# A change to a kernel

A Trainium2 kernel in raw Bass. Each change is traced through the code before it is run; then its result is given, and at the end why.

## The inputs

From the reference program:

~~~python
D_MODEL = 1024
BATCH = 1
SEQ = 1024
DEPTH = 2
N_A = max(1, DEPTH // 2)
N_B = DEPTH - N_A
D_CONV = D_MODEL
CONV_K = 3
N_HEADS = 16
HEAD_DIM = D_MODEL // N_HEADS
D_ATTN = N_HEADS * HEAD_DIM
Q_BLOCK = 128
EPS = 1e-6
DEPTH_2 = 1
HEAD_DIM_2 = 64
SWA_HEADS = 8
SWA_KV_HEADS = 2
SWA_GROUP = SWA_HEADS // SWA_KV_HEADS
WINDOW = 128
DIFF_HEADS = 4
DIFF_VDIM = 2 * HEAD_DIM_2
BLOCK = 128
D_FF = 2816
CONV_WIDTH = 3
RMS_EPS = 1e-6
NEG_INF = -1e30
SWA_Q = SWA_HEADS * HEAD_DIM_2
SWA_KV = SWA_KV_HEADS * HEAD_DIM_2
DIFF_QK = DIFF_HEADS * 2 * HEAD_DIM_2
DIFF_V = DIFF_HEADS * DIFF_VDIM
IN_COLS = SWA_Q + 2 * SWA_KV + 2 * DIFF_QK + DIFF_V + 2 * D_MODEL
_drawn_inputs = setup_inputs
def setup_inputs(seed=0):
    out = dict(first_inputs(seed))
    for name, value in second_inputs(seed + 1).items():
        if name != "x":
            out[name + "_2"] = value
    return out
def setup_inputs(seed=0):
    import zlib
    import numpy as np
    out = dict(_drawn_inputs(seed))
    spreads = {}
    factors = {'a_mod_b': 3.803,
     'a_norm_g': 3.612,
     'kv_mod_b': 8.0,
     'kv_norm_g': 8.0,
     'b_mod_b': 8.0,
     'b_norm_g': 8.0,
     'final_norm_g': 2.803,
     'norm1_g_2': 8.0,
     'swa_sinks_2': 200.0,
     'diff_subln_g_2': 45.981,
     'norm2_g_2': 8.0,
     'conv_b_2': 25.121,
     'final_g_2': 22.742}
    for name, (base, spread) in spreads.items():
        noise = np.random.default_rng([zlib.crc32(name.encode()), seed]).standard_normal(out[name].shape)
        drawn = base * np.exp(spread * noise) if base else spread * noise
        out[name] = __import__('jax').numpy.asarray(drawn.astype(out[name].dtype))
    for name, factor in factors.items():
        out[name] = (out[name] * factor).astype(out[name].dtype)
    return out
~~~

## The kernel

This version passes the check below. Parts that the changes do not touch are left out, as marked.

~~~python
from contextlib import ExitStack
import numpy as np
import concourse.bass as bass
from concourse import mybir
F32 = mybir.dt.float32
F32R = mybir.dt.float32r
ALU = mybir.AluOpType
ACT = mybir.ActivationFunctionType
AX_X = mybir.AxisListType.X
P = 128
T = 1024
D = 1024
KC = D // P
HALF = T // 2
NQ = HALF // P
NT = T // P
DH = 64
# ... lines 18 to 27 left out
QSCALE = DH ** -0.5
# ... lines 29 to 33 left out
MODS = [("a_mod_w", 0, 0), ("a_mod_w", 1, 0), ("a_mod_w", 2, 0), ("kv_mod_w", 0, 0), ("kv_mod_w", 1, 0),
# ... lines 35 to 67 left out
U_IN2 = U_BOUT + 2 * KC
# ... lines 69 to 86 left out
SEVENS = {U_IN2: 15, U_FFN: FC - 2}
LAST_IN2 = SEVENS[U_IN2] - 1
# ... lines 89 to 94 left out
QK = 4
P1, P2, P6, P5, P7, P4, P3 = range(7)
# ... lines 97 to 126 left out
SWA_STEPS = 2 * SWA_HEADS
# ... lines 128 to 132 left out
PAIRS, PROBS = 3, 3
# ... lines 134 to 183 left out
        before = [used[b] for b in takes if used[b] is not None]
# ... lines 185 to 191 left out
def program(nc, a, out, known):
    names = {}
    ctx = ExitStack()
    with ctx:
        def sem(name):
            return ctx.enter_context(nc.semaphore(name))
        base = -(-nc.sbuf_base // 64) * 64
        KIB = 1024
        AT_X, AT_A, AT_B = base, base + 32 * KIB, base + 96 * KIB
# ... lines 201 to 203 left out
        def at(name, offset, shape, dt=F32):
            return nc.alloc_sbuf_tensor_at(name, [P] + shape, dt, offset=offset)
# ... lines 206 to 211 left out
        M = [at(f"M{i}", AT_M + 4 * KIB * i, [T]) for i in range(5)]
# ... lines 213 to 245 left out
        keys = [[at(f"keys{n}{part}", place + 4 * part * KIB * (2 if n == 2 else 1), [T], F32R) for part in range(2)]
                for n, place in enumerate((AT_X, AT_X + 8 * KIB, AT_W + 8 * KIB))]
        vals = [at("vals0", AT_X + 16 * KIB, [T]), at("vals1", AT_X + 20 * KIB, [T]),
# ... lines 249 to 252 left out
        pair = [(prob[3], vals[1]), (prob[0], prob[1]), (prob[2], vals[3])]
# ... lines 254 to 263 left out
        PS = ctx.enter_context(nc.psum_tensor("PS", [P, 8, HALF], F32))
# ... lines 265 to 271 left out
        k2_dram = scratch("k2_dram", [2, D, T])
        va_dram = scratch("va_dram", [P, T])
# ... lines 274 to 309 left out
        def seven_sum(which):
            return X[:, {P5: 0, P6: 1, P7: 4, P3: 5}[which], HALF:T]
# ... lines 312 to 315 left out
        def seven_weight(q, i, which, part):
            if which < 2:
                return w_first[:, which, part, :]
            if which == P3:
                return Xr[:, 2 + part, HALF:T]
            if which == P7 and q == U_IN2 and i == LAST_IN2:
                return Xr[:, part, HALF:T]
            return Xr[:, {P6: 0, P5: 4, P7: 6, P4: 2}[which] + part, 0:HALF]
        def token_sum(which, c):
            return opBf[:, {P5: 0, P7: 0, P6: 0, P4: 1}[which], (QK if which == P6 else 0) + c,
                        slice(0, HALF) if which in (P5, P4) else slice(HALF, T)]
        def token_part(which, part, c):
            lower, upper = slice(0, HALF), slice(HALF, T)
            if which == P1:
                return opA[:, part, c, lower]
            if which in (P2, P3):
                return opA[:, part, QK + c, lower if which == P2 else upper]
            if part:
                return opB[:, {P5: 0, P7: 0, P6: 0, P4: 1}[which], (QK if which == P6 else 0) + c,
                           lower if which in (P5, P4) else upper]
            return {P6: opB[:, 1, c, upper], P5: opB[:, 1, QK + c, upper],
                    P7: opA[:, 0, c, upper], P4: opA[:, 1, c, upper]}[which]
        def seven_bank(i, which):
            return (0 if i % 2 else 4) + {P1: 0, P6: 0, P7: 0, P2: 1, P5: 2, P3: 2, P4: 3}[which]
# ... lines 340 to 359 left out
            if hf == 0:
                return opB[:, part, k, 0:HALF] if g == 2 else opA[:, part, k, g * HALF:(g + 1) * HALF]
            return (opB[:, part, k, HALF:T], opA[:, part, k, 0:HALF], opA[:, part, min(k + 2, KC - 1), HALF:T])[g]
        def split_at(q, i):
            u0 = QUADS[q]
            return [u0 + i + 2] * (i + 2 < 2 * KC) + [q + i - 13] * (i >= 13)
        def sq_slot(n, j):
            if n in ("fin1", "n1"):
                return opBf[:, 1, j % 2, HALF:T]
            return squares[:, j % 2, HALF:T]
        def banks(b):
            return PS[:, b:b + 2, :].rearrange("p b t -> p (b t)")
        pe_done, act_done, dve_done, pool_done = sem("pe_done"), sem("act_done"), sem("dve_done"), sem("pool_done")
        lam_in = sem("lam_in")
        vec_in = [sem(f"vec_in{s}") for s in range(2)]
        first_mod_in = [[sem(f"first_mod_in{g}_{kc}") for kc in range(KC)] for g in range(FIRST_MODS)]
        x_in = [sem(f"x_in{tb}") for tb in range(NT)]
        w_in = [sem(f"w_in{s}") for s in range(2)]
        mod_in = [sem(f"mod_in{s}") for s in range(2)]
        x_out = sem("x_out")
        x_back = [sem(f"x_back{j}") for j in range(KC)]
        stored = [sem(f"stored{s}") for s in range(2)]
        v_stored = [sem(f"v_stored{s}") for s in range(2)]
        head_in = [sem(f"head_in{s}") for s in range(2)]
# ... lines 384 to 389 stand in the diff
        x_half = [sem(f"x_half{hf}") for hf in range(2)]
        seven_in = [sem(f"seven_in{s}") for s in range(2)]
        in2_stored = [sem(f"in2_stored{row}") for row in range(2)]
        rstd_out, rstd_in, gates_in = sem("rstd_out"), sem("rstd_in"), sem("gates_in")
        gates_late = sem("gates_late")
        z_stored = [sem(f"z_stored{s}") for s in range(2)]
        z_chunk = [sem(f"z_chunk{k}") for k in range(KC)]
        z_group = {(0, 1): sem("z_group_a"), (0, 2): sem("z_group_b"), (1, 0): sem("z_group_c"), (1, 2): sem("z_group_d")}
        total = {}
        def now(s):
            return total.get(id(s), 0)
        def step(s, *name, by=1):
            total[id(s)] = now(s) + by
            if name:
                names[name] = now(s)
        def at(*name):
            return known.get(name, 0)
        def split_by(u):
            return dve_done if u in SPLIT_BY_DVE else pool_done
        def reader(u):
            if u < U_AOUT:
                return act_done if u % 4 in (0, 3) else dve_done
            if u >= U_FFN:
                return act_done if u % 2 == 0 else dve_done
            on_act = (range(U_KV + KC, U_QZ), range(U_QZ + KC, U_BOUT), range(U_IN2 + 13, U_BRANCH))
            return act_done if any(u in r for r in on_act) else dve_done
        def col(rows, name):
            at0 = 0
            for t, rs in enumerate((ROWS0, ROWS1, ROWS2)):
                at0 = t * P
                for n, many in rs:
                    if n == name:
                        return at0
                    at0 += many
            raise KeyError(name)
        C = {n: col(None, n) for rs in (ROWS0, ROWS1, ROWS2) for n, _ in rs}
        EPS_COL, SILU_C, GS, SINK, LAM = 0, 1, 17, 25, 33
        LAMS, SUBG, NSINK, MX, RS, RI, QS = 37, 38, 39, 47, 63, 79, 95
        block = ctx.enter_context(nc.Block())
        ROW_PLACES = (2, 3, 4, 0)
        MISC_FREE = {"kv": "a"}
        def row_bank(tb):
            return 0 if tb == 6 else 4 if tb == 7 else 4 + 2 * (tb % 2)
        def source(u):
            name, col0, row0, chunks, _ = UNITS[u]
            if name == "branch":
                return [(a["w_branch_swa_2"][0], col0, 0, 4, 0), (a["w_branch_diff_2"][0], col0, 0, 4, 4)]
            w = a[name]
# ... lines 438 to 450 stand in the diff
                if q == 1:
                    sp.wait_ge(pe_done, at("seven", U_IN2, LAST_IN2, P3))
                elif q < 3:
                    sp.wait_ge(pe_done, at("sec_S", 4 * q + 7, 0))
                else:
                    former, fm = diff_map(q - 3)
# ... lines 457 to 472 stand in the diff
                sp.dma_start(vals[2 * (j % 2)][:], vd_dram[j]).then_inc(v_in[j % 2], 16)
                step(v_in[j % 2], "v_in", "diff", j, by=16)
            def queries(c):
                for e in range(2):
                    for part in range(2):
                        sp.dma_start(opA[part * DH:(part + 1) * DH, e, c, :].bitcast(F32),
                                     q2_dram[part, c * P + e * DH:c * P + (e + 1) * DH, :]).then_inc(q_in[c], 16)
                        step(q_in[c], "q_in", c, by=16)
            def query_half(c, e, hf):
                t = slice(hf * HALF, (hf + 1) * HALF)
                for part in range(2):
                    sp.dma_start(opA[part * DH:(part + 1) * DH, e, c, t].bitcast(F32),
                                 q2_dram[part, c * P + e * DH:c * P + (e + 1) * DH, t]).then_inc(q_half[c][hf], 16)
                    step(q_half[c][hf], "q_half", c, hf, by=16)
            def branch_weights(n):
                u = U_BRANCH + n
                for w, col0, row0, chunks, k0 in source(u):
                    src = w[row0:row0 + chunks * P, col0:col0 + P].rearrange("(k p) n -> p k n", p=P)
                    sp.dma_start(branch_raw(n)[:, k0:k0 + chunks, :], src).then_inc(w_in[u % 2], 16)
                    step(w_in[u % 2], "w_in", u, by=16)
            sp.wait_ge(in2_stored[0], at("in2_stored", U_IN2 + 16))
            sp.wait_ge(in2_stored[1], at("in2_stored", U_IN2 + 17))
            sp.wait_ge(pe_done, at("seven", U_IN2, LAST_IN2, P1))
            for c in range(4):
                for e in range(2):
                    query_half(c, e, 0)
            sp.wait_ge(pe_done, at("seven", U_IN2, LAST_IN2, P7))
            sp.wait_ge(dve_done, at("seven_w", U_IN2, LAST_IN2, P3))
            query_half(0, 0, 1)
            swa_keys_values(0)
            sp.wait_ge(pe_done, at("seven", U_IN2, LAST_IN2, P4))
# ... lines 504 to 507 left out
            sp.wait_ge(pe_done, at("seven", U_IN2, LAST_IN2, P3))
# ... lines 509 to 515 left out
            for row in range(2):
                sp.wait_ge(in2_stored[row], at("in2_stored", in2_unit(LAST_IN2, row)))
            for n in range(2):
                branch_weights(n)
            for n in EARLY_GATES:
                sp.dma_start(gates[:, n, :], gate_dram[n]).then_inc(gates_in, 16)
                step(gates_in, "gates_in", by=16)
# ... lines 523 to 543 left out
        def stick_pe(pe):
# ... lines 545 to 576 left out
            def values(n, part):
# ... lines 578 to 589 left out
                for kb in range(i + 1)[slice(middle, None) if part else slice(0, middle)]:
                    cols_of = slice(P if kb == i else 0, 2 * P)
                    ins = pe.matmul(PS[:, o, q0 + cols_of.start:q0 + 2 * P], head_v[s][:, kb * P:(kb + 1) * P],
                                    a_T[i // 2][kb // NQ][:, kb % NQ, cols_of],
                                    start=(h % 2 == 0 and i in (1, NT - 1) and kb == 0), stop=(h % 2 == 1 and kb == i),
                                    skip_group_check=True)
                if part:
                    ins.then_inc(pe_done, 1)
                    step(pe_done, "stick_v", n)
            pe.wait_ge(reader(U_BOUT - 1), at("free", U_BOUT - 1))
            pe.wait_ge(reader(U_BOUT - 2), at("free", U_BOUT - 2))
            pe.wait_ge(act_done, at("v_hi", U_QZ - 1))
            for n in range(STICK_ITEMS + VALUE_LAG + 1):
                if n < STICK_ITEMS:
                    scores(n)
                if n > VALUE_LAG:
                    part = (n - VALUE_LAG) % 2 == 0
                    values(n - VALUE_LAG - part, part)
                if 0 <= n - TURN_LAG < STICK_ITEMS:
                    turn(n - TURN_LAG)
        def piece_width(x, p):
            return HALF if x < SWA_STEPS else (min(NQ * p + NQ, diff_item(x)[1] + 1) - NQ * p) * P
        def turn_bank(c):
            return 4 + c % 2
        def copy_slot(x, p):
            return aT[:, COPY_PLACE[x, p] % 4, 0:piece_width(x, p)]
        def second_pe(pe):
            def swa_scores(x):
                n, hf = divmod(x, 2)
# ... lines 619 to 625 stand in the diff
                    i = NQ * hf + b
                    pieces = [(0, (i - 1) * P, 2 * P)] if i else [(0, 0, P), (P, 0, P)]
                    for at0, k0, width in pieces:
                        dst = PS[:, 2 * (x % 2) + b // 2, (b % 2) * 2 * P + at0:(b % 2) * 2 * P + at0 + width]
                        for part in range(2):
                            ins = pe.matmul(dst, opA[:, n % 2, n // 2, i * P:(i + 1) * P],
                                            keys[n // 4][part][:, k0:k0 + width], start=(part == 0), stop=(part == 1))
                ins.then_inc(pe_done, 1)
                step(pe_done, "sec_S", x, 0)
            def diff_scores(x, m):
                j, i = diff_item(x)
                q = 2 * j + 1 - m
                if m and (x - SWA_STEPS) % NT == 0:
                    pe.wait_ge(q_in[(4 + j)], at("q_in", 4 + j))
                if (x - SWA_STEPS) % NT in (0, NQ):
                    pe.wait_ge(k_in[key_slot(q)][(x - SWA_STEPS) % NT // NQ], at("k_in", "diff", q, (x - SWA_STEPS) % NT // NQ))
                if DIFF_FORMER[x] is not None:
                    pe.wait_ge(dve_done, at("sec_p", DIFF_FORMER[x], m))
                else:
                    pe.wait_ge(dve_done, at("sec_p", SWA_STEPS - 1, 0))
                for k0 in range(0, (i + 1) * P, HALF):
                    width = min(HALF, (i + 1) * P - k0)
                    for part in range(2):
                        ins = pe.matmul(PS[:, 2 * m + DIFF_BANK[x] + k0 // HALF, 0:width],
                                        opA[:, m, 4 + j, i * P:(i + 1) * P],
                                        keys[key_slot(q)][part][:, k0:k0 + width], start=(part == 0), stop=(part == 1))
# ... lines 652 to 658 left out
            def turn(x):
                pe.wait_ge(dve_done, at("sec_n", x))
                for p in range(second_pieces(x)):
                    c = PLACE[x, p]
                    src = prob[x % PROBS] if x < SWA_STEPS else pair[(x - SWA_STEPS) % PAIRS][0]
                    turn_free(c)
                    for kb in range(piece_width(x, p) // P):
                        ins = pe.transpose(PS[:, turn_bank(c), kb * P:(kb + 1) * P],
                                           src[:, (NQ * p + kb) * P:(NQ * p + kb + 1) * P], ident[:])
                    ins.then_inc(pe_done, 1)
                    step(pe_done, "sec_T", c)
            def swa_values(x):
                n, hf = divmod(x, 2)
                if x % 8 == 0:
                    pe.wait_ge(v_in[x // 8], at("v_in", "swa", x // 8))
                    pe.wait_ge(pool_done, at("val_zero", x // 8))
                if x % 4 < 2 and x >= 4:
                    pe.wait_ge(dve_done, at("swa_out", x // 4 - 1, hf))
                for p in range(2):
                    pe.wait_ge(act_done, at("sec_aT", x, p))
                    for b in (2 * p, 2 * p + 1):
                        i = NQ * hf + b
                        for w in range(0 if i else 1, 2):
                            kb, c = i - 1 + w, 2 * b + w - 4 * p
                            first = n % 2 == 0 and b == 0 and w == (0 if i else 1)
                            ins = pe.matmul(PS[:, 6 + hf, b * P:(b + 1) * P],
                                            vals[2 * (n // 4) + n % 2][:, kb * P:(kb + 1) * P],
# ... lines 686 to 689 left out
            def diff_values(x):
                j, i = diff_item(x)
                h = 2 * j + i // NQ
                if (x - SWA_STEPS) % NT == 0:
                    pe.wait_ge(v_in[j % 2], at("v_in", "diff", j))
# ... lines 695 to 699 left out
                for p in range(second_pieces(x)):
                    pe.wait_ge(act_done, at("sec_aT", x, p))
                    for c in range(piece_width(x, p) // P):
                        kb = NQ * p + c
                        ins = pe.matmul(PS[:, 6 + i // NQ, (i % NQ) * P:(i % NQ + 1) * P],
                                        vals[2 * (j % 2)][:, kb * P:(kb + 1) * P],
# ... lines 706 to 732 left out
            for t in range(SECOND_STEPS):
                x = turned_at(t)
                if x == 0:
                    pe.wait_ge(dve_done, at("block", U_IN2, LAST_IN2, 0, 1))
# ... lines 737 to 756 left out
        def stick_act(act):
            for n in range(STICK_ITEMS + OUT_LAG + 1):
# ... lines 759 to 771 left out
                if 0 <= m < STICK_ITEMS:
                    for p in range(stick_item(m)[1] // NQ + 1):
# ... lines 774 to 778 left out
                        dst = a_T[stick_item(m)[1] // 2][p][:, 0:len(kbs), m % 2 * P:m % 2 * P + P]
                        src = PS[:, 4 + c % 2, 0:len(kbs) * P].rearrange("p (k q) -> p k q", q=P)
                        act.activation(dst, src, ACT.Copy).then_inc(act_done, 1)
# ... lines 782 to 890 left out
        def second_dve(dve):
            def swa_probs(x):
# ... lines 893 to 898 left out
                else:
                    dve.wait_ge(pool_done, at("seven_sum", U_IN2, LAST_IN2, P3))
                    for row in range(2):
                        dve.wait_ge(act_done, at("in2_used", in2_unit(LAST_IN2, row)))
                for b in range(NQ):
                    k = slice(b * 2 * P, (b + 1) * 2 * P)
# ... lines 905 to 976 left out
            def swa_low(x):
                n, hf = divmod(x, 2)
                j, t = n // 2, slice(hf * HALF, (hf + 1) * HALF)
# ... lines 980 to 1010 left out
        def _(sp):
            def vectors(t, rs):
                r = 0
                for n, many in rs:
# ... lines 1015 to 1018 left out
                    step(vec_in[min(t, 1)], "vec_in", min(t, 1), by=16)
                    r += many
            def first_mod(g, ks):
                name, part, _ = MODS[g]
                for kc in ks:
                    sp.dma_start(first_mods[g][:, kc, :], a[name][0, kc * P:(kc + 1) * P, part * D:(part + 1) * D]).then_inc(first_mod_in[g][kc], 16)
                    step(first_mod_in[g][kc], "first_mod_in", g, kc, by=16)
            def first_weights(u):
                for w, col0, row0, chunks, k0 in source(u):
                    src = w[row0:row0 + chunks * P, col0:col0 + P].rearrange("(k p) n -> p k n", p=P)
                    sp.dma_start(w_raw[:, u % 2, k0:k0 + chunks, :], src).then_inc(w_in[u % 2], 16)
                    step(w_in[u % 2], "w_in", u, by=16)
            vectors(0, ROWS0)
            for tb in range(NT):
                sp.dma_start(x_rows[:, tb, :], a["x"][0, tb * P:(tb + 1) * P, :]).then_inc(x_in[tb], 16)
                step(x_in[tb], "x_in", tb, by=16)
# ... lines 1035 to 1040 left out
            step(vec_in[1], "vec_in", 1, by=16)
            sp.dma_start(lam_rows[:, 0:256], a["diff_lambda_2"].rearrange("o f d -> o (f d)").to_broadcast([P, 256])).then_inc(lam_in, 16)
            step(lam_in, "lam_in", by=16)
            def mod_loads(pieces):
                for n in pieces:
# ... lines 1046 to 1058 left out
                    step(mod_in[n % 2], "mod_in", n, by=16)
            def weights(u):
                if not (u < 2 or u - 2 in NO_UNIT):
                    sp.wait_ge(split_by(u - 2), at("split", u - 2))
                for n, (w, col0, row0, chunks, k0) in enumerate(source(u)):
                    src = w[row0:row0 + chunks * P, col0:col0 + P].rearrange("(k p) n -> p k n", p=P)
                    sp.dma_start(w_raw[:, u % 2, k0:k0 + chunks, :], src).then_inc(w_in[u % 2], 16)
                    step(w_in[u % 2], "w_in", u, by=16)
            def spill(n):
                sp.wait_ge(dve_done, at("x_free", n))
                sp.dma_start(x_dram, X[:].rearrange("p k t -> p (k t)")).then_inc(x_out, 16)
                step(x_out, "x_out", n, by=16)
            def reload(n):
# ... lines 1072 to 1076 left out
                for j in range(KC):
                    sp.dma_start(X[:, j, :], x_dram[:, j * T:(j + 1) * T]).then_inc(x_back[j], 16)
                    step(x_back[j], "x_back", n, j, by=16)
            def head_loads(h):
# ... lines 1081 to 1087 left out
                rows = slice(h * DH, (h + 1) * DH)
                key = f"head_in{s}"
                hi_at = slice(DH * (h % 2), DH * (h % 2) + DH)
                lo_at = slice(DH * (1 - h % 2), DH * (1 - h % 2) + DH)
                sp.dma_start(hin[hi_at, s, 0, :].bitcast(F32), k_dram[0, rows, :]).then_inc(head_in[h % 2], 16)
                step(head_in[h % 2], "head_in", h, by=16)
                sp.dma_start(hin[lo_at, s, 0, :].bitcast(F32), k_dram[1, rows, :]).then_inc(head_in[h % 2], 16)
                step(head_in[h % 2], "head_in", h, by=16)
                for part in range(2):
                    for place in (hi_at, lo_at):
                        sp.dma_start(hin[place, s, 1 + part, :].bitcast(F32), q_dram[part, rows, :]).then_inc(head_in[h % 2], 16)
                        step(head_in[h % 2], "head_in", h, by=16)
                if h >= 2:
                    sp.wait_ge(pe_done, at("stick_v", NT * (h - 1) - 1))
                parts_of = "p (b s d) -> p b s d"
                sp.dma_start(head_v[s][:].rearrange(parts_of, b=NT, s=2)[:, :, s, :],
                             v_dram[h // 2].rearrange(parts_of, b=NT, s=2)[:, :, s, :]).then_inc(value_in[h % 2], 16)
                step(value_in[h % 2], "value_in", h, by=16)
            def spill_half(q, hf):
                t = slice(hf * HALF, (hf + 1) * HALF)
                sp.wait_ge(dve_done, at("x_new", "n2" if q == U_FFN else "fin1", KC - 1, hf))
                sp.dma_start(x3_dram[:, :, t], X[:, :, t]).then_inc(x_half[hf], 16)
                step(x_half[hf], "x_half", q, hf, by=16)
            def reload_half_spilled(q, j):
                for hf in range(2):
                    sp.wait_ge(x_half[hf], at("x_half", q, hf))
                if q == U_FFN:
                    sp.wait_ge(pe_done, at("seven", q, SEVENS[q] - 1, P3))
# ... lines 1116 to 1118 left out
                step(x_back[j], "x_back", 2 if q == U_FFN else 1, j, by=16)
            def spill_rstd():
# ... lines 1121 to 1123 left out
                step(rstd_out, "rstd_out", by=16)
            def reload_rstd():
# ... lines 1126 to 1128 left out
                step(rstd_in, "rstd_in", by=16)
            def seven_load(q, i):
# ... lines 1131 to 1135 left out
                else:
                    sp.wait_ge(dve_done, at("seven_w", q, i - 2, P4 if i > 2 else P2))
                    sp.wait_ge(pool_done, at("seven_sum", q, i - 2, P3))
                for row in range(2):
                    src = seven_columns(q, i, row)
                    sp.dma_start((w_raw, w_odd)[i % 2][:, row], src.rearrange("(k p) n -> p k n", p=P)).then_inc(seven_in[i % 2], 16)
                    step(seven_in[i % 2], "seven_in", q, i, by=16)
            def z_load(hf, g, k):
                f = FGROUPS[g][0] + k
                sp.wait_ge(z_stored[f % 2], at("z_stored", f))
                if (hf, g) == (0, 0):
                    sp.wait_ge(pe_done, at("seven", U_FFN, SEVENS[U_FFN] - 1, P1 if k < QK else P2))
# ... lines 1148 to 1151 left out
                else:
                    sp.wait_ge(pe_done, at("seven", U_FFN, SEVENS[U_FFN] - 1, P3))
# ... lines 1154 to 1157 left out
                for part in range(2):
                    sp.dma_start(z_operand(hf, g, part, k).bitcast(F32), z_dram[f, part, :, hf * HALF:(hf + 1) * HALF]).then_inc(loaded, 16)
                    step(loaded, "z_in", hf, g, k, by=16)
            def row_gains():
                sp.wait_ge(pe_done, at("unit", down_unit(0, 1, KC - 1), 0))
                for e in range(2):
                    src = a["final_g_2"][e * HALF:(e + 1) * HALF].rearrange("(o d) -> o d", o=1)
                    sp.dma_start(g_rows[:, e, HALF:T], src.to_broadcast([P, HALF])).then_inc(g_in, 16)
                    step(g_in, "g_in", by=16)
# ... lines 1167 to 1170 left out
            for u in range(2, len(UNITS)):
# ... lines 1172 to 1200 left out
                if u == U_BRANCH + 5:
                    sp.wait_ge(pe_done, at("unit", U_BRANCH + 1, 1))
                    for n in LATE_GATES:
                        sp.dma_start(gates[:, n, :], gate_dram[n]).then_inc(gates_late, 16)
                        step(gates_late, "gates_late", by=16)
                if u in (U_IN2, U_FFN):
                    spill_half(u, 0)
                if u == U_DOWN:
# ... lines 1209 to 1211 left out
                    sp.wait_ge(dve_done, at("seven_w", U_FFN, SEVENS[U_FFN] - 2, P4))
                    sp.wait_ge(pool_done, at("seven_sum", U_FFN, SEVENS[U_FFN] - 2, P3))
# ... lines 1214 to 1240 left out
            for tb in range(NT):
                sp.wait_ge(dve_done, at("row_out", tb))
                sp.dma_start(out[0, tb * P:(tb + 1) * P, :], M[ROW_PLACES[tb % 4]][:]).then_inc(row_gone[tb % 4], 16)
                step(row_gone[tb % 4], "row_gone", tb, by=16)
# ... lines 1245 to 1247 left out
        def _(pool):
# ... lines 1249 to 1264 left out
            for n in range(SWA_HEADS):
                rows = slice(DH * (n % 2), DH * (n % 2) + DH)
                pool.wait_ge(pool_done, now(pool_done))
                pool.memset(small[rows, QS + n // 2:QS + n // 2 + 1], -QSCALE * 2.0 ** (n + 1)).then_inc(pool_done, 1)
                step(pool_done, "q_scales")
            def split(u):
# ... lines 1271 to 1276 left out
                if u in (U_DOWN, U_DOWN + 1):
                    pool.wait_ge(pe_done, at("seven", U_FFN, SEVENS[U_FFN] - 1, (P1, P2)[u - U_DOWN]))
                    pool.wait_ge(dve_done, at("seven_w", U_FFN, SEVENS[U_FFN] - 1, P4))
# ... lines 1280 to 1295 left out
            def stick_consts():
# ... lines 1297 to 1316 left out
                for e in range(2):
                    other = head_v[e][:].rearrange("p (b s d) -> p b s d", b=NT, s=2)[:, :, 1 - e, :]
                    pool.wait_ge(pool_done, now(pool_done))
                    pool.memset(other, 0.0).then_inc(pool_done, 1)
                    step(pool_done, "head_zero")
            def stick_pool():
                def finish(j, hf):
                    t = slice(hf * HALF, (hf + 1) * HALF)
# ... lines 1325 to 1344 left out
                        finish(e // NT // 2, stick_item(e)[1] // NQ)
            def second_pool():
                far = -MASKED * 512
                for hf in range(2):
                    w = bias[:, hf, :].rearrange("p (b k) -> p b k", b=NQ)
                    pool.wait_ge(pe_done, at("seven", U_IN2, LAST_IN2 - 1, P7))
                    pool.wait_ge(pool_done, now(pool_done))
                    pool.iota(w, pattern=[[0, NQ], [-1, 2 * P]], base=P, channel_multiplier=1,
                              allow_small_or_imprecise_dtypes=True).then_inc(pool_done, 1)
                    step(pool_done)
                    pool.wait_ge(pool_done, now(pool_done))
                    pool.affine_select(out=w, in_=w, compare_op=ALU.is_ge, fill=far, base=P,
                                       pattern=[[0, NQ], [-1, 2 * P]], channel_multiplier=1).then_inc(pool_done, 1)
                    step(pool_done)
                    pool.wait_ge(pool_done, now(pool_done))
                    pool.affine_select(out=w, in_=w, compare_op=ALU.is_gt, fill=far, base=0,
                                       pattern=[[0, NQ], [1, 2 * P]], channel_multiplier=-1).then_inc(pool_done, 1)
                    step(pool_done)
                pool.wait_ge(pool_done, now(pool_done))
                pool.memset(bias[:, 0, 0:P], far).then_inc(pool_done, 1)
                step(pool_done)
                names[("bias_s",)] = now(pool_done)
                for g in range(2):
                    if g:
                        pool.wait_ge(pe_done, at("seven", U_IN2, LAST_IN2, P3))
# ... lines 1370 to 1380 stand in the diff
                pool.iota(row, pattern=[[-1, T]], base=T - P, channel_multiplier=1,
                          allow_small_or_imprecise_dtypes=True).then_inc(pool_done, 1)
                step(pool_done)
                pool.wait_ge(pool_done, now(pool_done))
                pool.affine_select(out=row, in_=row, compare_op=ALU.is_ge, fill=far,
                                   base=T - P, pattern=[[-1, T]], channel_multiplier=1).then_inc(pool_done, 1)
                step(pool_done, "bias_d")
                def own_scale(x):
                    j, i = diff_item(x)
                    h = 2 * j + i // NQ
                    s0 = small[:, RS + x % 4 * 4:RS + x % 4 * 4 + 1]
                    pool.wait_ge(act_done, at("sec_e", x, 0))
                    pool.wait_ge(pool_done, now(pool_done))
                    pool.tensor_scalar(diff_diag[:, i, :], eps_of[:], s0, s0, ALU.mult, ALU.mult).then_inc(pool_done, 1)
                    step(pool_done, "sec_gd", x)
                def square_eps(h):
                    pool.wait_ge(act_done, at("sec_sq", h))
                    pool.wait_ge(pool_done, now(pool_done))
                    squares_of = half_tile(h)[:, 0, :].rearrange("p (b q) -> p b q", b=NQ)
                    pool.tensor_tensor(squares_of, squares_of,
                                       diff_diag[:, NQ * (h % 2):NQ * (h % 2) + NQ, :], ALU.add).then_inc(pool_done, 1)
                    step(pool_done, "sec_sq_eps", h)
                def low(h):
                    j, hf = divmod(h, 2)
                    t = slice(hf * HALF, (hf + 1) * HALF)
# ... lines 1406 to 1430 left out
            def weight_sums(q, i):
                a11, a12, a21, a22 = (seven_raw(i, r, k) for r in range(2) for k in range(2))
                for which, in0, in1, op in ((P5, a21, a22, ALU.add), (P6, seven_sum(P5), a11, ALU.subtract),
                                            (P7, a11, a21, ALU.subtract), (P3, a12, seven_sum(P6), ALU.subtract)):
                    pool.wait_ge(seven_in[i % 2], at("seven_in", q, i))
                    if i:
                        pool.wait_ge(dve_done, at("seven_w", q, i - 1, which))
# ... lines 1438 to 1457 left out
        def _(pe):
# ... lines 1459 to 1531 left out
            def sevens(q, i):
                def products(which, start, stop):
                    pe.wait_ge(dve_done, at("seven_w", q, i, which))
                    if i == 0 and which in (P5, P6, P7, P4):
# ... lines 1536 to 1542 left out
                    step(pe_done, "seven", q, i, which)
# ... lines 1544 to 1573 left out
                products(P7, False, True)
                products(P4, True, True)
                pe.wait_ge(dve_done, at("block", q, i, 1, 1))
                products(P3, False, True)
# ... lines 1578 to 1741 left out
        def _(act):
            def act_norm(n, hf):
                t = slice(hf * HALF, (hf + 1) * HALF)
# ... lines 1745 to 1782 left out
            def store_v(u, x, dst):
                act.wait_ge(act_done, at("v_hi", u))
                act.dma_start(dst, vplain[:, u % 2, 0, :]).then_inc(v_stored[u % 2], 16)
                step(v_stored[u % 2], "v_stored", u, by=16)
# ... lines 1787 to 1847 left out
            def square(n, j, hf):
                t = slice(hf * HALF, (hf + 1) * HALF)
                slot = (M[0] if j % 2 == 0 else M[2])[:, t] if n == "a" else sq_slot(n, j)
# ... lines 1851 to 1859 left out
                act.activation(slot, X[:, j, t], ACT.Square).then_inc(act_done, 1)
# ... lines 1861 to 1911 left out
            def weight_high(q, i, which):
# ... lines 1913 to 1918 left out
                if i:
                    act.wait_ge(pe_done, at("seven", q, i - 1, which))
                elif which < 2:
                    act.wait_ge(pe_done, at("unit", q + 3, 1))
                else:
                    act.wait_ge(x_half[which == P3], at("x_half", q, int(which == P3)))
                    act.wait_ge(dve_done, at("xn", NORM_OF[q], 2 * KC - 1))
                if (q, i, which) == (U_IN2, LAST_IN2, P7):
                    act.wait_ge(dve_done, at("seven_w", q, i, P5))
                    act.wait_ge(pool_done, at("seven_sum", q, i, P3))
# ... lines 1929 to 1931 left out
            def token_high(q, which, c):
                act.wait_ge(dve_done, at("token_sum", q, which, c))
                if which in (P7, P4):
# ... lines 1935 to 1938 left out
            def snap(q, i, n):
                act.wait_ge(pe_done, at("seven", q, i, (P1, P6, P7)[n]))
# ... lines 1941 to 1963 left out
            def in2_use(i, row):
# ... lines 1965 to 1969 left out
                if i > -2:
                    act.wait_ge(in2_stored[row], at("in2_stored", in2_unit(i - 1, row)))
# ... lines 1972 to 1985 left out
            def in2_store(i, row):
# ... lines 1987 to 1989 left out
                if in2_kind(u) == "parts":
                    act.wait_ge(dve_done, at("in2_lo", u))
                    dram, row0 = (q2_dram, n * P) if n < 8 else (k2_dram, (n - 8) * P)
                    for part in range(2):
                        act.dma_start(halves_of(dram[part, row0:row0 + P, :]), in2_stage(row, part).bitcast(F32)).then_inc(in2_stored[row], 16)
                        step(in2_stored[row], "in2_stored", u, by=16)
                elif in2_kind(u) == "value":
                    dst = va_dram if n == 13 else vd_dram[n - 14]
                    act.dma_start(halves_of(dst), in2_plain(row)).then_inc(in2_stored[row], 16)
                    step(in2_stored[row], "in2_stored", u, by=16)
                else:
                    act.dma_start(halves_of(gate_dram[n - 18]), in2_plain(row)).then_inc(in2_stored[row], 16)
                    step(in2_stored[row], "in2_stored", u, by=16)
            def in2_act():
# ... lines 2004 to 2011 left out
                weight_high(q, 0, P7)
                weight_high(q, 0, P3)
# ... lines 2014 to 2020 left out
                for c in range(QK):
                    token_high(q, P7, c)
# ... lines 2023 to 2032 left out
                for row in range(2):
                    in2_store(-2, row)
                snap(q, 0, 2)
                weight_high(q, 1, P6)
                weight_high(q, 1, P5)
                for row in range(2):
                    in2_use(-1, row)
                weight_high(q, 1, P7)
                weight_high(q, 1, P4)
                for row in range(2):
                    in2_store(-1, row)
                for i in range(1, SEVENS[q]):
                    turned = [in2_kind(in2_unit(i - 1, row)) == "value" for row in range(2)]
                    snap(q, i, 0)
                    weight_high(q, i + 1, P1)
                    weight_high(q, i, P3)
                    if not turned[0]:
                        in2_use(i - 1, 0)
                    weight_high(q, i + 1, P2)
                    if not turned[1]:
                        in2_use(i - 1, 1)
                    snap(q, i, 1)
                    weight_high(q, i + 1, P6)
                    weight_high(q, i + 1, P5)
                    for row in range(2):
# ... lines 2058 to 2063 stand in the diff
                    weight_high(q, i + 1, P4)
                for row in range(2):
                    in2_use(SEVENS[q] - 1, row)
                    in2_store(SEVENS[q] - 1, row)
            def act_hl(u, former, scale):
                act.wait_ge(pe_done, at("unit", u, 1))
                if former is not None:
                    act.wait_ge(stored[former % 2], at("stored", former))
                act.wait_ge(act_done, now(act_done))
                act.activation(stage[:, u % 2, 0, :], banks(bank(u, 0)), ACT.Copy, scale=scale).then_inc(act_done, 1)
                step(act_done, "hl_hi", u)
            def store_hl(u, dram, row0):
                act.wait_ge(dve_done, at("hl_lo", u))
                act.wait_ge(act_done, at("hl_hi", u))
                act.dma_start(dram[:, row0:row0 + P, :].rearrange("c p t -> p c t"), stage[:, u % 2, :, :].bitcast(F32)).then_inc(stored[u % 2], 16)
                step(stored[u % 2], "stored", u, by=16)
            def act_stores(us, places, scales, former):
                for i, u in enumerate(us):
                    act_hl(u, us[i - 2] if i >= 2 else former[i], scales[i])
                    if i:
                        store_hl(us[i - 1], *places[i - 1])
                store_hl(us[-1], *places[-1])
            act_stores([U_KV + i for i in QUAD_ORDER + tuple(range(4, KC))], [(k_dram, n * P) for n in range(KC)],
                       [1.0] * KC, (None, None))
            for n in range(KC - 1):
# ... lines 2089 to 2135 left out
            def z_store(f):
                act.wait_ge(dve_done, at("fl", f, 1))
                act.wait_ge(act_done, at("fh", f, 1))
                for part in range(2):
                    src = opB[:, part, QK + 2 * (f % 2):QK + 2 * (f % 2) + 2, 0:HALF].bitcast(F32)
                    act.dma_start(z_dram[f, part].rearrange("p (h t) -> p h t", h=2), src).then_inc(z_stored[f % 2], 16)
                    step(z_stored[f % 2], "z_stored", f, by=16)
# ... lines 2143 to 2160 left out
            weight_high(q, 0, P7)
            weight_high(q, 0, P3)
# ... lines 2163 to 2172 left out
            for c in range(QK):
                token_high(q, P7, c)
# ... lines 2175 to 2194 left out
            weight_high(q, 1, P7)
# ... lines 2196 to 2200 left out
            for i in range(1, SEVENS[q]):
# ... lines 2202 to 2204 left out
                weight_high(q, i, P3)
# ... lines 2206 to 2215 left out
                weight_high(q, i + 1, P7)
# ... lines 2217 to 2241 left out
        def _(dve):
            def mod_steps(pieces):
                for n in pieces:
# ... lines 2245 to 2247 left out
                    src = SILU_C + 8 * MODS[g][2] + kc
                    c = small[:, src:src + 1]
# ... lines 2250 to 2280 left out
            def sq_add(n, j, hf):
                t = slice(hf * HALF, (hf + 1) * HALF)
                slot = M[4][:, t] if n == "n1" else (M[0] if j % 2 == 0 else M[2])[:, t] if n == "a" else sq_slot(n, j)
                total = M[3] if n == "n1" else M[1]
                if j == 0:
                    dve.wait_ge(act_done, at("sq", n, j, hf))
                    dve.wait_ge(dve_done, now(dve_done))
                    dve.tensor_copy(total[:, t], slot).then_inc(dve_done, 1)
                    step(dve_done, "sq_add", n, j, hf)
                else:
                    dve.wait_ge(act_done, at("sq", n, j, hf))
                    dve.wait_ge(dve_done, now(dve_done))
                    dve.tensor_tensor(total[:, t], total[:, t], slot, ALU.add).then_inc(dve_done, 1)
                    step(dve_done, "sq_add", n, j, hf)
            def mean_n1(hf):
                t = slice(hf * HALF, (hf + 1) * HALF)
# ... lines 2297 to 2304 left out
            def rstd_n1(hf):
                t = slice(hf * HALF, (hf + 1) * HALF)
# ... lines 2307 to 2310 left out
            def xn_part(n, x, dead):
                r = M[3] if n == "n1" else M[1]
                hf, j = divmod(x, KC)
                t = slice(hf * HALF, (hf + 1) * HALF)
# ... lines 2315 to 2323 left out
            def lo_part(n, x):
                hf, j = divmod(x, KC)
                t = slice(hf * HALF, (hf + 1) * HALF)
# ... lines 2327 to 2394 left out
            def first_steps(g, ks):
                for kc in ks:
                    src = SILU_C + 8 * MODS[g][2] + kc
                    c = small[:, src:src + 1]
# ... lines 2399 to 2448 left out
            def conv(src, w, j, kc, hf, bias_col, name):
# ... lines 2450 to 2453 left out
                if b is None:
                    dve.wait_ge(dve_done, now(dve_done))
                    dve.tensor_scalar(o, src[:, t0:t0 + HALF], w_of(2), None, ALU.mult).then_inc(dve_done, 1)
                    step(dve_done)
                else:
                    dve.wait_ge(dve_done, now(dve_done))
                    dve.tensor_scalar(o, src[:, t0:t0 + HALF], w_of(2), b, ALU.mult, ALU.add).then_inc(dve_done, 1)
                    step(dve_done)
                for tap, back in ((1, 1), (0, 2)):
                    lo = max(0, back - t0)
                    dve.wait_ge(dve_done, now(dve_done))
                    dve.scalar_tensor_tensor(out=o[:, lo:], in0=src[:, t0 + lo - back:t0 + HALF - back],
                                             scalar=w_of(tap), in1=o[:, lo:], op0=ALU.mult, op1=ALU.add).then_inc(dve_done, 1)
                    step(dve_done, *(name or ()))
            for j in range(KC):
# ... lines 2469 to 2471 left out
                for hf in range(2):
                    t = slice(hf * HALF, (hf + 1) * HALF)
# ... lines 2474 to 2498 left out
                for hf in range(2):
                    t = slice(hf * HALF, (hf + 1) * HALF)
# ... lines 2501 to 2506 left out
            def residual(n, u, gate, j, hf, back=None):
                t = slice(hf * HALF, (hf + 1) * HALF)
# ... lines 2509 to 2541 left out
            def weight_low(q, i, which):
# ... lines 2543 to 2548 left out
                step(dve_done, "seven_w", q, i, which)
# ... lines 2550 to 2555 left out
            def token_sums(q, c):
                b11, b12 = hn_of(NORM_OF[q], c), hn_of(NORM_OF[q], KC + c)
                b21, b22 = hn_of(NORM_OF[q], QK + c), hn_of(NORM_OF[q], KC + QK + c)
                for which, out_of, in0, in1 in ((P5, b11, b12, b11), (P7, b12, b22, b12), (P6, b22, b22, b11),
# ... lines 2560 to 2563 left out
            def block_sum(q, i, row, hf):
                which, n = {(0, 0): (P2, 0), (0, 1): (P3, 1), (1, 0): (P4, 2), (1, 1): (P5, 2)}[row, hf]
                dve.wait_ge(pe_done, at("seven", q, i, which))
# ... lines 2567 to 2588 left out
            def in2_dve():
# ... lines 2590 to 2596 left out
                weight_low(q, 0, P7)
                weight_low(q, 0, P3)
# ... lines 2599 to 2601 left out
                for which in (P6, P5, P7, P4):
# ... lines 2603 to 2612 left out
                for i in range(SEVENS[q]):
                    if i:
                        weight_low(q, i + 1, P1)
                        weight_low(q, i, P3)
# ... lines 2617 to 2623 left out
                    weight_low(q, i + 1, P7)
# ... lines 2625 to 2627 left out
            def scale_x(n, gname, j, hf):
                t = slice(hf * HALF, (hf + 1) * HALF)
# ... lines 2630 to 2640 left out
            for n in range(KC):
# ... lines 2642 to 2645 left out
                for hf in range(2):
                    t = slice(hf * HALF, (hf + 1) * HALF)
# ... lines 2648 to 2658 left out
                for hf in range(2):
                    t = slice(hf * HALF, (hf + 1) * HALF)
# ... lines 2661 to 2663 left out
                for hf in range(2):
                    t = slice(hf * HALF, (hf + 1) * HALF)
# ... lines 2666 to 2713 left out
            weight_low(q, 0, P7)
            weight_low(q, 0, P3)
# ... lines 2716 to 2725 left out
            for c in range(QK):
                token_low(q, P7, c)
# ... lines 2728 to 2743 left out
            for i in range(SEVENS[q]):
                f = i + 2
                if i:
                    other_taps(f - 1, 1)
                    weight_low(q, i + 1, P1)
                    weight_low(q, i, P3)
# ... lines 2750 to 2757 left out
                weight_low(q, i + 1, P7)
# ... lines 2759 to 2806 left out
~~~

## The check

Each version is built for the chip and then run in the instruction-level simulator with its race detector on. The run must end, and the outputs must be finite and agree with the reference within bounds. A version can fail by a data race, a semaphore race, a deadlock, NaN or inf, wrong values, a read of memory that it has not written, or a refusal by the build. The simulator fills memory that was never written with NaN and refuses most reads of bytes that still belong to an earlier tile.

## Change 1, to the kernel above

~~~diff
--- before.py
+++ after.py
@@ -384,6 +384,7 @@
         value_in = [sem(f"value_in{s}") for s in range(2)]
         q_in = [sem(f"q_in{c}") for c in range(KC)]
         q_half = [[sem(f"q_half{c}_{hf}") for hf in range(2)] for c in range(4)]
+        first_k_in = sem("first_k_in")
         k_in, v_in = [[sem(f"k_in{s}_{hf}") for hf in range(2)] for s in range(3)], [sem(f"v_in{s}") for s in range(2)]
         row_gone = [sem(f"row_gone{s}") for s in range(4)]
         g_in = sem("g_in")
@@ -438,13 +439,19 @@
             if len(w.shape) == 3:
                 w = w[0]
             return [(w, col0, row0, chunks, 0)]
+        def dup(queue, landed, slot, rows, name, cols_of):
+            for part in range(2):
+                for place in range(2):
+                    queue.dma_start(keys[slot][part][place * DH:(place + 1) * DH, cols_of].bitcast(F32),
+                                    k2_dram[part, rows, cols_of]).then_inc(landed, 16)
+                    step(landed, *name, by=16)
+        def first_keys(act):
+            act.wait_ge(in2_stored[0], at("in2_stored", U_IN2 + 16))
+            act.wait_ge(in2_stored[1], at("in2_stored", U_IN2 + 17))
+            act.wait_ge(pe_done, at("seven", U_IN2, LAST_IN2, P7))
+            act.wait_ge(dve_done, at("seven_w", U_IN2, LAST_IN2, P3))
+            dup(act, first_k_in, 0, slice(0, DH), ("k_in", "swa", 0), slice(0, T))
         def second_loads(sp):
-            def dup(slot, hf, rows, name, cols_of):
-                for part in range(2):
-                    for place in range(2):
-                        sp.dma_start(keys[slot][part][place * DH:(place + 1) * DH, cols_of].bitcast(F32),
-                                     k2_dram[part, rows, cols_of]).then_inc(k_in[slot][hf], 16)
-                        step(k_in[slot][hf], *name, by=16)
             def diff_keys(q):
                 j, m = diff_map(q)
                 slot = key_slot(q)
@@ -457,16 +464,13 @@
                     sp.wait_ge(pe_done, at("sec_S", SWA_STEPS + NT * former + NT - 1, fm))
                 rows = slice((1 + j) * P + m * DH, (1 + j) * P + m * DH + DH)
                 for hf in range(2):
-                    dup(slot, hf, rows, ("k_in", "diff", q, hf), slice(hf * HALF, (hf + 1) * HALF))
+                    dup(sp, k_in[slot][hf], slot, rows, ("k_in", "diff", q, hf), slice(hf * HALF, (hf + 1) * HALF))
             def swa_keys_values(g):
                 if g:
                     sp.wait_ge(pe_done, at("seven", U_IN2, LAST_IN2, P3))
-                dup(g, 0, slice(g * DH, (g + 1) * DH), ("k_in", "swa", g), slice(0, T))
-                for e in range(2):
-                    dst = vals[2 * g + e][:].rearrange("p (b s d) -> p b s d", b=NT, s=2)[:, :, e, :]
-                    src = va_dram.rearrange("p (b s d) -> p b s d", b=NT, s=2)[:, :, g, :]
-                    sp.dma_start(dst, src).then_inc(v_in[g], 16)
-                    step(v_in[g], "v_in", "swa", g, by=16)
+                    dup(sp, k_in[g][0], g, slice(g * DH, (g + 1) * DH), ("k_in", "swa", g), slice(0, T))
+                sp.dma_start(vals[3 * g][:], va_dram).then_inc(v_in[g], 16)
+                step(v_in[g], "v_in", "swa", g, by=16)
             def diff_value(j):
                 x = 8 * j + 7
                 sp.wait_ge(pe_done, at("sec_pv", x, second_pieces(x) - 1))
@@ -619,7 +623,7 @@
                 if x % 4 < 2:
                     pe.wait_ge(q_half[n // 2][hf], at("q_half", n // 2, hf))
                 if x % 8 == 0:
-                    pe.wait_ge(k_in[n // 4][0], at("k_in", "swa", n // 4))
+                    pe.wait_ge(k_in[1][0] if n // 4 else first_k_in, at("k_in", "swa", n // 4))
                 if x >= 2:
                     pe.wait_ge(dve_done, at("sec_p", x - 2, 0))
                 for b in range(NQ):
@@ -1370,11 +1374,19 @@
                     else:
                         pool.wait_ge(pe_done, at("seven", U_IN2, LAST_IN2, P5))
                         pool.wait_ge(dve_done, at("seven_w", U_IN2, LAST_IN2, P3))
-                    for e in range(2):
-                        other = vals[2 * g + e][:].rearrange("p (b s d) -> p b s d", b=NT, s=2)[:, :, 1 - e, :]
-                        pool.wait_ge(pool_done, now(pool_done))
-                        pool.memset(other, 0.0).then_inc(pool_done, 1)
-                        step(pool_done, "val_zero", g)
+                    parts_of = "p (b s d) -> p b s d"
+                    whole = vals[3 * g][:].rearrange(parts_of, b=NT, s=2)
+                    other = vals[1 + g][:].rearrange(parts_of, b=NT, s=2)
+                    pool.wait_ge(pool_done, now(pool_done))
+                    pool.memset(other[:, :, g, :], 0.0).then_inc(pool_done, 1)
+                    step(pool_done)
+                    pool.wait_ge(v_in[g], at("v_in", "swa", g))
+                    pool.wait_ge(pool_done, now(pool_done))
+                    pool.tensor_copy(other[:, :, 1 - g, :], whole[:, :, g, :]).then_inc(pool_done, 1)
+                    step(pool_done)
+                    pool.wait_ge(pool_done, now(pool_done))
+                    pool.memset(whole[:, :, 1 - g, :], 0.0).then_inc(pool_done, 1)
+                    step(pool_done, "val_zero", g)
                 row = bias[:, 0, :]
                 pool.wait_ge(dve_done, at("sec_p", SWA_STEPS - 2, 0))
                 pool.wait_ge(pool_done, now(pool_done))
@@ -2058,6 +2070,8 @@
                         if turned[row]:
                             in2_use(i - 1, row)
                     in2_store(i - 1, 0)
+                    if i == LAST_IN2:
+                        first_keys(act)
                     snap(q, i, 2)
                     in2_store(i - 1, 1)
                     weight_high(q, i + 1, P7)
~~~

### Trace

1. Hunks in order.
   - A new semaphore `first_k_in` is added.
   - `dup` moves out of `second_loads` and takes a queue and a semaphore. `first_keys(act)` is new: four DMAs into `keys[0][0..1]`.
   - `diff_keys` calls the new `dup` on `sp` with `k_in[slot][hf]`.
   - `swa_keys_values(g)` loads keys only for g=1. It loads values with one DMA of `va_dram` into `vals[3*g]`, so `v_in[g]` gets 16 where it got 32.
   - `swa_scores` at x=0 waits on `first_k_in`, and at x=8 on `k_in[1][0]`.
   - In `second_pool`, each g now does a memset of half of `vals[1+g]`, a wait on `v_in[g]`, a `tensor_copy` and a second memset.
   - `in2_act` calls `first_keys(act)` at i = `LAST_IN2` = 14.

2. Bytes written by `first_keys`. `keys[0]` sits at `AT_X` + 0 and + 4 KiB, which is `X[:, 0:2, :]`. Tenants in the last seven step are P6 weights (`Xr[:, 0+part, 0:HALF]`), the special P7 weights (`Xr[:, part, HALF:T]`), sum P5 (`X[:,0,HALF:T]`) and sum P6 (`X[:,1,HALF:T]`). The removed sp path waited for `in2_stored[0/1]` of units 16/17, P1, P7 and `seven_w` P3. `first_keys` keeps all but P1, and P1 is issued earlier on PE. The Trainium skill, on TensorE, says matmuls complete in program order, so P7 covers P1 and P6.

3. Do the sum readers also finish? The P3 sum is `ALU.subtract` of `a12` and `seven_sum(P6)`, made by pool. By the printed names, DVE `seven_w` P3 follows the pool sum and the act high part. The P5 and P6 weights were consumed by PE before P7. These are the same edges the former sp DMA rested on. The body of `weight_low` is left out, but the target bytes and the two deciding waits have not changed.

4. Does act need its own completion wait before a DMA on its own queue? Its relevant accesses to `X[:,0:2]` are `weight_high` reads of sums and writes of P6/P7 weights. Those writes were read by PE products whose increments act waits for, so completion is established through `pe_done`. Issue order is not relied on.

5. Can act deadlock in `first_keys`? At i=14 the act order is snap 0, `weight_high(P3)`, the uses, snap 1, store(13, 0), then the new waits.
   - P7 of step 14 is what the next line, `snap(q, i, 2)`, waits for in any case. Its weights were made at i=13.
   - `seven_w` 14 P3 comes from `weight_low(q, i, P3)` at the head of DVE's trip 14, after P1 of i+1. It needs act's `weight_high(q,14,P3)`, already issued, and the pool sum. Neither needs snap 2.
   - The `in2_stored` thresholds are for units 16/17. The store code has n 0..7 query, 8..12 key, 13 to `va_dram`, 14..17 to `vd_dram` and 18 up to gates. There are 17 trips of two rows (i from -2 to 14), which puts 16/17 at i=6 if the order is linear. `in2_unit` is left out. With that order `in2_use` has already waited past these values by trip 14, so no cycle appears.

6. Is the `k2_dram` data for group 0 ready? Unit 8 writes rows 0..127 before unit 16 on the same row semaphore, and each `in2_use` waits for the previous store. The threshold for 16 therefore means the key store landed. The skill warns about DMAs in flight sharing one semaphore; here reuse is gated row by row.

7. Counts on `first_k_in`. 2 parts × 2 places × 16 = 64, recorded as ("k_in","swa",0). PE waits for that name on `first_k_in`, so all four must land. `k_in[0][0]` now starts at the first diff load. Its names come from `step` on the same semaphore, so the thresholds shift together. `diff_keys(0)` overwrites slot 0 after `sec_S` 7, itself behind PE's `first_k_in` wait.

8. Value contents, g=0. Formerly `vals[0]` had s=0 = source group 0 and s=1 = 0, while `vals[1]` had s=0 = 0 and s=1 = group 0. Now `whole = vals[0]`, `other = vals[1]`: `other` s=0 is zeroed, `other` s=1 is copied from `whole` s=0, then `whole` s=1 is zeroed. Same result. g=1: `whole = vals[3]`, `other = vals[2]`. `other` s=1 is zeroed, `other` s=0 is copied from `whole` s=1, and `whole` s=0 is zeroed. The former layout had group 1 at `vals[2]` s=0 and `vals[3]` s=1, so this matches too. All 1024 columns of each tile are written.

9. Regions newly written by the value DMA. `vals[0]` is `X[:,4]`, holding P5 weight part 0 and sum P7; `vals[1]` is `X[:,5]`, holding P5 part 1 and sum P3. The DMA follows sp's waits on P7 and `seven_w` P3, which also preceded the old interleaved write of the same tile. The pool memset keeps P5 and `seven_w` P3. For g=1 the full write of `vals[3]` follows sp's P3 wait, the very wait pool had for the s=0 half. The addresses of `vals[2]` and `vals[3]` are left out. The old DMA touched every other 64-column block of both, so a tenant wider than one such block was already met.

10. Pool ordering. Pool's cores are not a barrier to one another, per the skill on GPSIMD. Each new instruction has `pool.wait_ge(pool_done, now(pool_done))` before it, so the copy's read of `whole` ends before the memset, whose half (1-g) is in any case disjoint from the copied half g. The copy reads after `v_in[g]` ≥ 16, with one DMA giving exactly 16. Operands are fp32 SBUF [128, 8, 64] on both sides, legal for GpSimd.

11. Does the new pool wait close a cycle? For g=0, sp needs P7, `seven_w` P3 and a query half, all produced without later pool work; `bias_s` is already recorded. For g=1, sp needs P3. Some lines around that call are left out, but a printed `diff_keys(0)` wait, `sec_S` 7, would need no later pool work than `bias_s` and `val_zero` 0. PE values at x=8 already waited for `v_in[1]`. Pool's following work waits for `sec_p` of x=14, later still.

12. Reuse afterwards. `diff_value(0)` writes `vals[0]` after `sec_pv` 7. PE waited for both `v_in` and `val_zero` at x=0, and `val_zero` is now stepped on the last of the pool writes, so pool's reads and writes are behind it. Pool has observed `v_in[0]` before the second increment can occur, which also closes a semaphore race. Group 1 repeats this at x=8 and `sec_pv` 15.

13. Weighing. No fault appears. The riskiest new access is the act-queue write of `keys[0]` over live weights and sums. It is closed by `act.wait_ge(pe_done, ... P7)` and `act.wait_ge(dve_done, ... P3)`. Remaining doubt lies in the left-out `in2_unit` order and the sp lines around group 1. The forecast is a pass.

Verdict before the run: it passes the check (chance of passing: 86 in 100).

### Result

The version passed the check. It also gave the right result on a Trainium2 chip.

## Why change 1 passed

A near version deadlocked:

~~~text
DeadlockException: Deadlock detected!
simulate(): machine quiescent with 52 timeline(s) still parked — deadlock:
  core 0 I-1141: parked on SemWait { wait: SyncWait { sync_type: semaphore, id: 100, ant_name: Some("pe_done"), wait_mode: sem_ge_imm, wait_value: Some(750), wait_reg: None }, receive_overhead_ns: 0 }
  core 0 I-12053: parked on SemWait { wait: SyncWait { sync_type: semaphore, id: 168, ant_name: Some("k_in0_0"), wait_mode: sem_ge_imm, wait_value: Some(256), wait_reg: None }, receive_overhead_ns: 29 }
~~~

From that version to this one:

~~~diff
--- before.py
+++ after.py
@@ -385,4 +385,5 @@
         q_in = [sem(f"q_in{c}") for c in range(KC)]
         q_half = [[sem(f"q_half{c}_{hf}") for hf in range(2)] for c in range(4)]
+        first_k_in = sem("first_k_in")
         k_in, v_in = [[sem(f"k_in{s}_{hf}") for hf in range(2)] for s in range(3)], [sem(f"v_in{s}") for s in range(2)]
         row_gone = [sem(f"row_gone{s}") for s in range(4)]
@@ -439,10 +440,10 @@
                 w = w[0]
             return [(w, col0, row0, chunks, 0)]
-        def dup(queue, slot, hf, rows, name, cols_of):
+        def dup(queue, landed, slot, rows, name, cols_of):
             for part in range(2):
                 for place in range(2):
                     queue.dma_start(keys[slot][part][place * DH:(place + 1) * DH, cols_of].bitcast(F32),
-                                    k2_dram[part, rows, cols_of]).then_inc(k_in[slot][hf], 16)
-                    step(k_in[slot][hf], *name, by=16)
+                                    k2_dram[part, rows, cols_of]).then_inc(landed, 16)
+                    step(landed, *name, by=16)
         def first_keys(act):
             act.wait_ge(in2_stored[0], at("in2_stored", U_IN2 + 16))
@@ -450,5 +451,5 @@
             act.wait_ge(pe_done, at("seven", U_IN2, LAST_IN2, P7))
             act.wait_ge(dve_done, at("seven_w", U_IN2, LAST_IN2, P3))
-            dup(act, 0, 0, slice(0, DH), ("k_in", "swa", 0), slice(0, T))
+            dup(act, first_k_in, 0, slice(0, DH), ("k_in", "swa", 0), slice(0, T))
         def second_loads(sp):
             def diff_keys(q):
@@ -464,9 +465,9 @@
                 rows = slice((1 + j) * P + m * DH, (1 + j) * P + m * DH + DH)
                 for hf in range(2):
-                    dup(sp, slot, hf, rows, ("k_in", "diff", q, hf), slice(hf * HALF, (hf + 1) * HALF))
+                    dup(sp, k_in[slot][hf], slot, rows, ("k_in", "diff", q, hf), slice(hf * HALF, (hf + 1) * HALF))
             def swa_keys_values(g):
                 if g:
                     sp.wait_ge(pe_done, at("seven", U_IN2, LAST_IN2, P3))
-                    dup(sp, g, 0, slice(g * DH, (g + 1) * DH), ("k_in", "swa", g), slice(0, T))
+                    dup(sp, k_in[g][0], g, slice(g * DH, (g + 1) * DH), ("k_in", "swa", g), slice(0, T))
                 sp.dma_start(vals[3 * g][:], va_dram).then_inc(v_in[g], 16)
                 step(v_in[g], "v_in", "swa", g, by=16)
@@ -623,5 +624,5 @@
                     pe.wait_ge(q_half[n // 2][hf], at("q_half", n // 2, hf))
                 if x % 8 == 0:
-                    pe.wait_ge(k_in[n // 4][0], at("k_in", "swa", n // 4))
+                    pe.wait_ge(k_in[1][0] if n // 4 else first_k_in, at("k_in", "swa", n // 4))
                 if x >= 2:
                     pe.wait_ge(dve_done, at("sec_p", x - 2, 0))
~~~

The risky point is the threshold for the moved key load. `step` counts in the order in which the engine programs are traced, not the order in which they run, and the `sp` block is traced before the `act` block. In the near version `first_keys` incremented `k_in[0][0]`, which `sp` had already stepped for the diff keys.

The message shows a wait of 256 on `k_in0_0`. One `dup` is 4 DMAs × 16 = 64. The number fits three diff loads of slot 0 (192) plus the act load (64), although `key_slot` is left out. At run time the act load comes first and gives only 64. The later loads wait for scores, as in `sp.wait_ge(pe_done, at("sec_S", 4 * q + 7, 0))`, so PE and the loads wait for each other. The parked `pe_done` wait for 750 is likely this line; the message does not name the pair.

Here `dup(act, first_k_in, 0, ...)` counts alone, so the threshold is 64, and PE waits on `first_k_in` when `n // 4` is 0. The rule comes from the code (`total[id(s)] = now(s) + by`), and the message confirms it. In the original kernel `sp` issued and counted all these loads itself, in one order. The near version on a chip: not run.

The trace in hindsight. The forecast was right. Step 7 decided it: it counted 4 × 16 = 64 on `first_k_in` and had PE wait on that same semaphore. It did not state the risk that the separate semaphore removes, namely that counts follow trace order across the `sp` and `act` blocks; only half of the reason is there.



Steps 5, 9 and 11 rested partly on left-out lines: the order in `in2_unit`, the addresses of `vals[2]` and `vals[3]`, and the `sp` lines around group 1. The pass settles for the simulator that these form no deadlock and no race, and the chip run gave the right result.

To carry over. When a DMA moves to another engine's queue and thresholds are counted while engine programs are traced, recount each shared semaphore in trace order and compare it with run order. If the two differ, check that the moved load has its own semaphore and that its waiter names it.
